# A change to a kernel

A Trainium2 kernel in Tile for eight cores. Each change is traced through the code before it is run; then its result is given, and at the end why.

## The inputs

From the reference program:

~~~python
D_MODEL = 1024
BATCH = 1
SEQ = 256
DEPTH = 4
CHUNK = 64
N_MIXERS = 3
N_RET = (DEPTH + 2) // 3
N_CONV = (DEPTH + 1) // 3
N_SB = DEPTH // 3
RET_HEADS = 4
RET_DK = D_MODEL // RET_HEADS
RET_DV = 2 * D_MODEL // RET_HEADS
ROPE_BASE = 10000.0
CONV_WIDTH = 31
SB_HEADS = 16
SB_DH = D_MODEL // SB_HEADS
SB_BLOCK = 128
D_FF = 4 * D_MODEL
EPS = 1e-6
kernel_name = "hybrid_ret_conv_stickbreak_trunk"
_drawn_inputs = setup_float32
def setup_float32(seed: int = 0) -> dict:
    key = jax.random.key(0)
    ks = iter(jax.random.split(key, 32))
    f32 = jnp.float32
    def nrm(shape, scale):
        return jax.random.normal(next(ks), shape, f32) * scale
    def gain(shape):
        return 1.0 + 0.02 * jax.random.normal(next(ks), shape, f32)
    D = D_MODEL
    return {
        "x": jax.random.normal(next(ks), (BATCH, SEQ, D), f32),
        "norm_mix": gain((DEPTH, D)),
        "norm_ffn": gain((DEPTH, D)),
        "ret_w_in": nrm((N_RET, D, 6 * D), D ** -0.5),
        "ret_q_norm": gain((N_RET, RET_DK)),
        "ret_k_norm": gain((N_RET, RET_DK)),
        "ret_gn_w": gain((N_RET, 2 * D)),
        "ret_gn_b": nrm((N_RET, 2 * D), 0.01),
        "ret_w_out": nrm((N_RET, 2 * D, D), (2 * D) ** -0.5),
        "conv_pw1_w": nrm((N_CONV, D, 2 * D), D ** -0.5),
        "conv_pw1_b": nrm((N_CONV, 2 * D), 0.01),
        "conv_dw_w": nrm((N_CONV, CONV_WIDTH, D), CONV_WIDTH ** -0.5),
        "conv_dw_b": nrm((N_CONV, D), 0.01),
        "conv_ln_w": gain((N_CONV, D)),
        "conv_ln_b": nrm((N_CONV, D), 0.01),
        "conv_pw2_w": nrm((N_CONV, D, D), D ** -0.5),
        "conv_pw2_b": nrm((N_CONV, D), 0.01),
        "sb_w_in": nrm((N_SB, D, 3 * D), D ** -0.5),
        "sb_q_norm": gain((N_SB, SB_DH)),
        "sb_k_norm": gain((N_SB, SB_DH)),
        "sb_w_out": nrm((N_SB, D, D), D ** -0.5),
        "ffn_w1": nrm((DEPTH, D, D_FF), D ** -0.5),
        "ffn_w2": nrm((DEPTH, D_FF, D), D_FF ** -0.5),
        "final_norm": gain((D,)),
    }
def setup_float32(seed=0):
    import zlib
    import numpy as np
    out = dict(_drawn_inputs(seed))
    spreads = {}
    factors = {'ret_q_norm': 3.941,
     'ret_k_norm': 3.81,
     'ret_gn_w': 3.886,
     'ret_gn_b': 7.832,
     'conv_pw1_b': 8.0,
     'conv_dw_b': 5.859,
     'conv_ln_w': 5.426,
     'conv_ln_b': 8.0,
     'conv_pw2_b': 7.444,
     'sb_q_norm': 28.374,
     'sb_k_norm': 27.884,
     'final_norm': 8.431}
    for name, (base, spread) in spreads.items():
        noise = np.random.default_rng([zlib.crc32(name.encode()), seed]).standard_normal(out[name].shape)
        drawn = base * np.exp(spread * noise) if base else spread * noise
        out[name] = __import__('jax').numpy.asarray(drawn.astype(out[name].dtype))
    for name, factor in factors.items():
        out[name] = (out[name] * factor).astype(out[name].dtype)
    return out
def setup_inputs():
    return {k: jnp.asarray(v).astype(jnp.bfloat16) for k, v in setup_float32(0).items()}
~~~

## The kernel

This version passes the check below. Parts that the changes do not touch are left out, as marked.

~~~python
import numpy as np
import ml_dtypes
from concourse import mybir
import concourse.bass as bass
AX = ("core_a", "core_b", "hbm")
AF = mybir.ActivationFunctionType
ALU = mybir.AluOpType
F32 = mybir.dt.float32
F16 = mybir.dt.float16
BF = mybir.dt.bfloat16
EPS = 1e-6
T = 128
ALLCORES = [list(range(8))]
def input_shard_spec():
    return {
        "norm_ffn": (None, AX),
        "final_norm": (AX,),
        "ret_gn_w": (None, AX),
        "ret_gn_b": (None, AX),
        "ret_w_out": (None, AX, None),
        "conv_dw_w": (None, None, AX),
        "conv_dw_b": (None, AX),
# ... lines 23 to 30 left out
def _consts():
# ... lines 32 to 37 left out
    cb = np.concatenate([i128, neg, blk], 1).astype(ml_dtypes.bfloat16)
# ... lines 39 to 44 left out
    for r in range(8):
        lg = np.log(1.0 - 2.0 ** (-5.0 - (r // 2)))
        D = np.exp(lg * np.abs(idx[:, None] - idx[None, :])) * ((idx[:, None] // 64) <= (idx[None, :] // 64)) / 16.0
# ... lines 48 to 50 left out
def kernel(tc, ins, outs):
    nc = tc.nc
    out = outs[0]
    V, S, G, PE = nc.vector, nc.scalar, nc.gpsimd, nc.tensor
    S.preload_act_table_set("natural_log_exp_and_others")
    cb_np, ch_np, dec_np, idf_np = _consts()
    cb_d = nc.inline_tensor(cb_np, "c_bf")
    ch_d = nc.inline_tensor(ch_np, "c_fh")
    dec_d = nc.inline_tensor(dec_np, "c_dec")
    idf_d = nc.inline_tensor(idf_np, "c_idf")
    pid = nc.partition_id()
    head = pid // 2
    from contextlib import ExitStack
    with ExitStack() as es:
        wp = es.enter_context(tc.sbuf_pool(name="wp", bufs=1))
        cp = es.enter_context(tc.sbuf_pool(name="cp", bufs=1))
        xp = es.enter_context(tc.sbuf_pool(name="xp", bufs=1))
        tp = es.enter_context(tc.sbuf_pool(name="tp", bufs=2))
        pp = es.enter_context(tc.psum_pool(name="pp", bufs=1))
        def ps_mm(name):
            return pp.tile([128, 512], F32, name=name, tag="mm", bufs=5)
        def ps_sm(name):
            return pp.tile([128, 512], F32, name=name, tag="sm", bufs=3)
        def tmp(shape, dt, name, tag, bufs=2):
            return tp.tile(shape, dt, name=name, tag=tag, bufs=bufs)
        x_d = ins["x"]
        paced = []
        def dma(o, i, pace=0):
            d = nc.sync.dma_start(out=o, in_=i)
            if pace and len(paced) >= pace:
                tc.add_manual_dep(
                    d.ins,
                    paced[-pace].ins.name,
                    mybir.DependencyInfo(mybir.DependencyClass.Sync, mybir.DependencyReason.DATA),
                    reason="bound the loads in flight",
                )
            paced.append(d)
            return d
        def wload(shape, src, name, tag=None, bufs=1, pieces=1, pace=0):
            t = wp.tile(shape, BF, name=name, tag=tag or name, bufs=bufs)
            k = shape[1]
            for p in range(pieces):
                a, b = p * k // pieces, (p + 1) * k // pieces
                dma(t[:, a:b, :], src[:, a:b, :], pace)
            return t
        def kp(ap):
            return ap.rearrange("(k p) n -> p k n", p=128)
        W = {}
        def ld_ret(j, n, pace=0):
            wi = ins["ret_w_in"]
            if n == "o":
                src = kp(ins["ret_w_out"][j])
                W["o", j] = wload([128, 2, 1024], src, f"wo{j}", "wo", pieces=2, pace=pace)
                return
            if n == "v":
                t = wp.tile([128, 8, 512], BF, name=f"wv{j}", tag="wv", bufs=1)
                for h, off in enumerate((pid * 256 + 2048, head * 1024 + 2304 - pid * 256)):
                    for a in (0, 4):
                        dma(t[:, a : a + 4, h * 256 : h * 256 + 256], kp(wi[j, :, bass.ds(off, 256)])[:, a : a + 4, :], pace)
                W["v", j] = t
                return
            off = {"q": head * 256, "k": head * 256 + 1024, "g": pid * 256 + 4096}[n]
            W[n, j] = wload([128, 8, 256], kp(wi[j, :, bass.ds(off, 256)]), f"w{n}{j}", f"w{n}", pieces=2, pace=pace)
        def load_ffn(l, pace):
            W["1", l] = wload([128, 8, 512], kp(ins["ffn_w1"][l]), f"w1_{l}", "w1", bufs=3, pieces=8, pace=pace)
            W["2", l] = wload([128, 4, 1024], kp(ins["ffn_w2"][l]), f"w2_{l}", "w2", bufs=2, pieces=4, pace=pace)
        xin = [cp.tile([128, 1024], BF, name=f"xin{s}") for s in range(2)]
        cb = cp.tile([128, 384], BF, name="cb")
        ch = cp.tile([128, 640], F16, name="ch")
        vec_a = cp.tile([12, 128], BF, name="vec_a")
        xs_in = cp.tile([128, 2, 128], BF, name="xs_in")
        dec = cp.tile([128, 256], F32, name="dec")
        idf = cp.tile([128, 128], F32, name="idf")
        vec = cp.tile([24, 128], BF, name="vec")
        vec2 = cp.tile([40, 128], BF, name="vec2")
        dma(xin[0][:], x_d[0, 0:128, :])
        dma(cb[:], cb_d[:, :])
        dma(vec_a[0:8, :], ins["norm_mix"][0].rearrange("(a b) -> a b", b=128))
        dma(vec_a[8:10, :], ins["ret_q_norm"][0].rearrange("(a b) -> a b", b=128))
        dma(vec_a[10:12, :], ins["ret_k_norm"][0].rearrange("(a b) -> a b", b=128))
        dma(idf[:], idf_d[:, :])
        dma(ch[:], ch_d[:, :])
        dma(xin[1][:], x_d[0, 128:256, :])
        ld_ret(0, "k")
        ld_ret(0, "q")
        rows = [
            (0, 31, ins["conv_dw_w"][0]),
            (31, 32, ins["conv_pw1_b"][:, bass.ds(pid * 128, 128)]),
            (32, 33, ins["conv_pw1_b"][:, bass.ds(pid * 128 + 1024, 128)]),
            (33, 34, ins["conv_dw_b"][:, :]),
            (34, 35, ins["conv_ln_w"][:, :]),
            (35, 36, ins["conv_ln_b"][:, :]),
            (36, 37, ins["conv_pw2_b"][:, :]),
        ]
        for a, b, src in rows:
            dma(vec2[a:b, :], src)
        for i, nm in enumerate(("sb_q_norm", "sb_k_norm")):
            for hh in range(2):
                dma(vec2[37 + i : 38 + i, hh * 64 : hh * 64 + 64], ins[nm][:, :])
        ld_ret(0, "v")
        dma(dec[:], dec_d[bass.ds(pid * 128, 128), :])
        dma(xs_in[:], x_d[0, :, bass.ds(pid * 128, 128)].rearrange("(s p) c -> p s c", p=128))
        ld_ret(0, "g")
        for a, b, src in [
            (0, 4, ins["norm_mix"][:, bass.ds(pid * 128, 128)]),
            (4, 8, ins["norm_ffn"][:, :]),
            (8, 9, ins["final_norm"][:].rearrange("(a b) -> a b", a=1)),
            (9, 13, ins["ret_gn_w"][:, :].rearrange("j (a b) -> (j a) b", b=128)),
            (13, 17, ins["ret_gn_b"][:, :].rearrange("j (a b) -> (j a) b", b=128)),
            (17, 19, ins["ret_q_norm"][1].rearrange("(a b) -> a b", b=128)),
            (19, 21, ins["ret_k_norm"][1].rearrange("(a b) -> a b", b=128)),
        ]:
            dma(vec[a:b, :], src)
        ld_ret(0, "o")
        load_ffn(0, 3)
        wi = ins["conv_pw1_w"]
        W["cg"] = wload([128, 8, 128], kp(wi[0, :, bass.ds(pid * 128 + 1024, 128)]), "wcg", pieces=2, pace=3)
        W["ca"] = wload([128, 8, 128], kp(wi[0, :, bass.ds(pid * 128, 128)]), "wca", pieces=2, pace=3)
        W["c2"] = wload([128, 8, 128], kp(ins["conv_pw2_w"][0]), "wc2", pieces=2, pace=3)
        load_ffn(1, 3)
        wi = ins["sb_w_in"]
        for i, nm in enumerate("qkv"):
            W["s" + nm] = wload([128, 8, 128], kp(wi[0, :, bass.ds(pid * 128 + 1024 * i, 128)]), "ws" + nm, pieces=2, pace=3)
        W["so"] = wload([128, 1, 1024], kp(ins["sb_w_out"][0]), "wso", pace=3)
        load_ffn(2, 3)
        for n in "kqvgo":
            ld_ret(1, n, 3)
        load_ffn(3, 3)
        idb, neg, blk = cb[:, 0:128], cb[:, 128:256], cb[:, 256:384]
        idh = ch[:, 0:128]
        def const(shape, dt, val, name):
            t = cp.tile(shape, dt, name=name)
            G.memset(t[:], val)
            return t
        eps_t = const([128, 1], F32, EPS, "eps_t")
        one_t = const([128, 1], F32, 1.0, "one_t")
        o8 = const([8, 128], F32, 1.0 / 1024, "o8")
        onec = const([128, 1], BF, 1.0, "onec")
        onech = const([128, 1], F16, 1.0, "onech")
        c256 = const([128, 128], BF, 1.0 / 256, "c256")
        c512 = const([128, 128], BF, 1.0 / 512, "c512")
        k1024 = const([128, 128], F32, 1.0 / 1024, "k1024")
        ones_scan = const([128, 256], F32, 1.0, "ones_scan")
        hb = cp.tile([128, 30 + 256], F16, name="hb")
        G.memset(hb[:, 0:30], 0.0)
        def act(o, i, f, bias=0.0, scale=1.0):
            return S.activation(o, i, f, bias=bias, scale=scale)
        def bc2(ap, n):
            return ap.unsqueeze(1).to_broadcast([ap.shape[0], n, ap.shape[1]])
        vaT = cp.tile([128, 12], F32, name="vaT")
        pv = pp.tile([128, 12], BF, name="pv_a", tag="sm", bufs=3)
        PE.transpose(pv[:], vec_a[:], cb[0:12, 0:12])
        V.tensor_copy(vaT[:], pv[:])
        vT = cp.tile([128, 21], F32, name="vT")
        vT2 = cp.tile([128, 39], F32, name="vT2")
        def load_cols(dst, src, n, name):
            pv2 = pp.tile([128, n], BF, name=name, tag="sm", bufs=3)
            PE.transpose(pv2[:], src[0:n, :], cb[0:n, 0:n])
            V.tensor_copy(dst[:], pv2[:])
        def col(i):
            return vT[:, i : i + 1]
        def col2(i):
            return vT2[:, i : i + 1]
        def rot_tables(j):
            gq = [vaT[:, 8:9], vaT[:, 9:10]] if j == 0 else [col(17), col(18)]
            gk = [vaT[:, 10:11], vaT[:, 11:12]] if j == 0 else [col(19), col(20)]
            C = cp.tile([128, 4, 256], F16, name=f"rc{j}", tag="rc", bufs=1)
            Sn = cp.tile([128, 4, 256], F16, name=f"rs{j}", tag="rs", bufs=1)
            e = V
            for i, g in enumerate(gk + gq):
                e.tensor_scalar(C[:, i, :], ch[:, 128:384], g, None, ALU.mult)
                e.tensor_scalar(Sn[:, i, :], ch[:, 384:640], g, None, ALU.mult)
            return C, Sn
        every, part_r, ev = {}, {}, {}
        for s in range(2):
            eb_ = [xp.tile([128, 8, 128], F16, name=f"ev_{g}{s}") for g in range(2)]
            pb_ = [xp.tile([128, 8, 128], F16, name=f"pr_{g}{s}") for g in range(2)]
            sb_ = [xp.tile([8, 128], F32, name=f"st_{g}{s}") for g in range(2)]
# ... lines 229 to 231 left out
            every["c2", s] = xp.tile([128, 8, 128], F16, name=f"ev_c2{s}")
            for i, n in enumerate(["m0", "f0", "f1", "m2", "f2", "m3", "f3"]):
                part_r[n, s] = pb_[i % 2]
            ev["ln", s] = xp.tile([8, 256], F32, name=f"stl_{s}")
# ... lines 236 to 239 left out
        NL = 8
        pending = []
        def settle():
            slot, src = pending.pop(0)
            cc.wait_inc(cc.sems[n_sems + slot], G.remote_dma_broadcast_local_sem_inc, acquire_for_writing=[src[:]], block_collective=True)
        def bcast(dst, src, **kw):
            if len(pending) >= NL - 2:
                settle()
            i = n_sent[0]
            n_sent[0] += 1
            inc = cc.remote_dma_broadcast_einops(dst[:], src[:], remote_sem=cc.sems[i], local_sem=cc.sems[n_sems + i % NL], **kw)
            pending.append((i % NL, src))
            cc.wait_inc(cc.sems[i], inc, acquire=[dst[:]])
        def allgather(n, s, src):
            bcast(every[n, s], src, repeat="R p f -> S p R f")
            return every[n, s]
        def alltoall(n, s, src):
            bcast(part_r[n, s], src, rearrange="R p S f -> S p R f")
            return part_r[n, s]
        def rowgather(n, s, ps_row, m):
            st = tmp([1, m], F32, f"row_{n}{s}", f"row{m}", 3 if m == 128 else 2)
            act(st[:], ps_row, AF.Copy)
            bcast(ev[n, s], st, repeat="R p f -> S (R p) f")
            return ev[n, s]
        def rowbc(e, m, lhsT, name):
            p = ps_sm(name)
            PE.matmul(p[:, 0:m], lhsT, e[:], start=True, stop=True)
            return p
        def rsqrt(o, i, bias, scale, name):
            t = tmp(list(o.shape), F32, "ln_" + name, f"ln{o.shape[-1]}_{len(o.shape)}", 2)
            act(t[:], i, AF.Ln, bias=bias, scale=scale)
            act(o, t[:], AF.Exp, scale=-0.5)
        def sigmoid(x, shape, name):
            c = tmp(shape, F32, "sgc_" + name, f"sgc{len(shape)}", 2)
            act(c[:], x, AF.Exp, scale=-1.0)
            act(c[:], c[:], AF.Ln, bias=one_t[:])
            act(c[:], c[:], AF.Exp, scale=-1.0)
            return c
        X = [None, None]
        XP = [None, None]
        def set_pre(s, w, name, extra=None):
            xp_ = tmp([128, 128], F32, f"xpre_{name}{s}", f"xpre{s}", 2)
            if extra is None:
                V.tensor_scalar(xp_[:], X[s][:], w, None, ALU.mult)
            else:
                V.tensor_scalar(xp_[:], X[s][:], extra, w, ALU.add, ALU.mult)
            XP[s] = xp_
        def residual(s, ps_sum, w, name, bias=None):
            xw = tmp([128, 128], F16, f"xw_{name}{s}", f"xw{s}", 2)
            V.scalar_tensor_tensor(xw[:], ps_sum, w, XP[s][:], ALU.mult, ALU.add)
            e = allgather(name, s, xw)
            xn = tmp([128, 128], F32, f"x_{name}{s}", f"x{s}", 2)
            if bias is None:
                V.tensor_tensor(xn[:], ps_sum, X[s][:], ALU.add)
            else:
                V.scalar_tensor_tensor(xn[:], ps_sum, bias, X[s][:], ALU.add, ALU.add)
            X[s] = xn
            yield 0.5, 1.2
            sq = tmp([128, 128], BF, f"sq_{name}{s}", f"sq{s}", 2)
            act(sq[:], xn[:], AF.Square)
            pr = ps_sm(f"psq_{name}{s}")
            PE.matmul(pr[0:1, 0:128], onec[:], sq[:], start=True, stop=True)
            st = rowgather("x" + name, s, pr[0:1, 0:128], 128)
            HSTATE[s] = (e, st)
            yield 0.1, 0.9
        def norm_row(s, st, name, want_b=False, want_c=False):
            p = ps_sm(f"pms_{name}{s}")
            if isinstance(st, tuple):
                PE.matmul(p[:, 0:128], k1024[:], st[1][:], start=True, stop=True)
                c, c_scale = st[0][:], 1.0 / 1024
            else:
                PE.matmul(p[:, 0:128], o8[:], st[:], start=True, stop=True)
                if want_c:
                    PE.matmul(p[:, 128:129], st[:], o8[:, 0:1], start=True, stop=True)
                c, c_scale = p[:, 128:129], 1.0
            rb = tmp([128, 128], F32, f"rb_{name}{s}", f"rb{s}", 2)
            rsqrt(rb[:], p[:, 0:128], eps_t[:], 1.0, f"rb{name}{s}")
            eb = rc = vs = None
            if want_b:
                eb = tmp([128, 128], F32, f"eb_{name}{s}", f"eb{s}", 2)
                V.tensor_scalar(eb[:], p[:, 0:128], EPS, EPS, ALU.add, ALU.mult)
            if want_c:
                vs = tmp([128, 1], F32, f"vs_{name}{s}", f"vs{s}", 2)
                V.tensor_scalar(vs[:], c, c_scale, EPS, ALU.mult, ALU.add)
                rc = tmp([128, 1], F32, f"rc_{name}{s}", f"rcc{s}", 2)
                rsqrt(rc[:], vs[:], 0.0, 1.0, f"rc{name}{s}")
            return rb, eb, rc, vs
        def mm_k(po, lhs, rhs):
            n = len(lhs)
            for i in range(n):
                PE.matmul(po, lhs[i], rhs[i], start=(i == 0), stop=(i == n - 1))
        def sum_parts(pr, name):
            p = ps_sm(name)
            for r in range(8):
                PE.matmul(p[:, 0:128], idh, pr[:, r, :], start=(r == 0), stop=(r == 7))
            return p[:, 0:128]
        def out_proj(s, w, src_chunks, name, rows=None):
            rows = rows or list(range(len(src_chunks)))
            part = tmp([128, 8, 128], F16, f"part_{name}{s}", f"part{s}", 2)
            for hb_ in range(2):
                p = ps_mm(f"po_{name}{s}{hb_}")
                for m in range(4):
                    mb = hb_ * 4 + m
                    mm_k(p[:, m * 128 : (m + 1) * 128], [w[:, c, mb * 128 : (mb + 1) * 128] for c in rows], src_chunks)
                dst = part[:, hb_ * 4 : hb_ * 4 + 4, :].rearrange("p a b -> p (a b)")
                if hb_ == 0:
                    act(dst, p[:], AF.Copy)
                    yield 0.27 * len(rows), 0
                else:
                    act(dst[:, 0:256], p[:, 0:256], AF.Copy)
                    V.tensor_copy(dst[:, 256:512], p[:, 256:512])
            PR[s] = alltoall(name, s, part)
            yield 0.27 * len(rows), 2.6
        PR = [None, None]
        K2, VV, SKR, HSTATE = {}, {}, {}, {}
        def ret_layer(s, l, j, tabs, e, st):
            C, Sn = tabs
            nm = f"r{l}{s}"
            sl = slice(s * 128, (s + 1) * 128)
            kq = tp.tile([128, 4, 128], F16, name=f"kq_{nm}", tag=f"kq{s}", bufs=1)
            K2[l, s] = kq
            sq = tmp([128, 4, 128], BF, f"rsq_{nm}", "rsq", 2)
            for i, wn in enumerate(("k", "q")):
                pk = ps_mm(f"p{wn}_{nm}")
                for c in range(2):
                    mm_k(pk[:, c * 128 : (c + 1) * 128], [W[wn, j][:, k, c * 128 : (c + 1) * 128] for k in range(8)], [e[:, k, :] for k in range(8)])
# ... lines 366 to 382 left out
            v = tp.tile([128, 512], F16, name=f"v_{nm}", tag=f"v{s}", bufs=1)
# ... lines 384 to 389 left out
            skr = tp.tile([128, 1], F32, name=f"skr_{nm}", tag=f"skr{s}", bufs=1)
# ... lines 391 to 400 left out
            for sc in range(s + 1):
                kk = K2[l, sc]
                mm_k(psc[:, sc * 128 : (sc + 1) * 128], [kk[:, c, :] for c in range(2)], [kq[:, 2 + c, :] for c in range(2)])
            at = tmp([128, 2, 128], F16, f"at_{nm}", "at", 2)
            for sc in range(s + 1):
                d = dec[:, 0:128] if sc == s else dec[:, 128:256]
                V.scalar_tensor_tensor(at[:, sc, :], psc[:, sc * 128 : (sc + 1) * 128], SKR[l, sc][:], d, ALU.mult, ALU.mult)
            yield 0.25, 0
            pg = ps_mm(f"pg_{nm}")
            for c in range(2):
                mm_k(pg[:, c * 128 : (c + 1) * 128], [W["g", j][:, k, c * 128 : (c + 1) * 128] for k in range(8)], [e[:, k, :] for k in range(8)])
            yield 1.05, 0
            py = ps_mm(f"py_{nm}")
            for c in range(4):
                mm_k(py[:, c * 128 : (c + 1) * 128], [VV[l, sc][:, c * 128 : (c + 1) * 128] for sc in range(s + 1)], [at[:, sc, :] for sc in range(s + 1)])
            ysq = tmp([128, 4, 128], BF, f"ysq_{nm}", "ysq", 2)
            act(ysq[:].rearrange("p a b -> p (a b)"), py[:], AF.Square)
            gs = tmp([128, 2, 128], F32, f"gs_{nm}", "gs", 2)
            V.tensor_tensor(gs[:], pg[:, 0:256].rearrange("p (a b) -> p a b", a=2), bc2(rb[:], 2), ALU.mult)
            V.tensor_scalar(gs[:], gs[:], -80.0, None, ALU.max)
            sg = sigmoid(gs[:], [128, 2, 128], nm)
            V.tensor_tensor(sg[:], sg[:], gs[:], ALU.mult)
            ya = tmp([128, 2, 128], F32, f"ya_{nm}", "ya", 2)
            sgb = tmp([128, 2, 128], F16, f"sgb_{nm}", "sgb", 2)
            for c in range(2):
                V.scalar_tensor_tensor(ya[:, c, :], py[:, c * 128 : (c + 1) * 128], col(9 + 2 * j + c), sg[:, c, :], ALU.mult, ALU.mult)
                act(sgb[:, c, :], sg[:, c, :], AF.Copy, scale=col(13 + 2 * j + c))
            pst = ps_sm(f"pst_{nm}")
            PE.matmul(pst[:, 0:128], idf[:], epsb[:], start=True, stop=False)
            yield 0.5, 0.5
            for c in range(4):
                PE.matmul(pst[:, 0:128], c512[:], ysq[:, c, :], start=False, stop=(c == 3))
            rs = tmp([128, 128], F32, f"rs_{nm}", "rsg", 2)
            rsqrt(rs[:], pst[:, 0:128], 0.0, 1.0, f"gn{nm}")
            yg = tmp([128, 2, 128], F16, f"yg_{nm}", "yg", 2)
            V.tensor_tensor(yg[:], ya[:], bc2(rs[:], 2), ALU.mult)
            yield 0.3, 1.4
            yield from out_proj(s, W["o", j], [sgb[:, c, :] for c in range(2)] + [yg[:, c, :] for c in range(2)], f"m{l}", [0, 1, 0, 1])
            yield from residual(s, sum_parts(PR[s], f"psum_{nm}"), col(4 + l), f"f{l}")
        def ffn(s, l):
            e, st = HSTATE[s]
            nm = f"f{l}{s}"
            set_pre(s, col(l + 1) if l < 3 else col(8), nm)
            tt = tmp([128, 4, 128], F16, f"tt_{nm}", "tt", 2)
            rb = None
            for h2 in range(2):
                p = ps_mm(f"pz_{nm}{h2}")
                for m in range(2):
                    mb = h2 * 2 + m
                    mm_k(p[:, m * 128 : (m + 1) * 128], [W["1", l][:, k, mb * 128 : (mb + 1) * 128] for k in range(8)], [e[:, k, :] for k in range(8)])
                if h2 == 0:
                    rb = norm_row(s, st, f"f{l}")[0]
                u = tmp([128, 2, 128], F32, f"u_{nm}{h2}", "u", 2)
                V.scalar_tensor_tensor(u[:], p[:, 0:256].rearrange("p (a b) -> p a b", a=2), 0.0, bc2(rb[:], 2), ALU.max, ALU.mult)
                act(tt[:, h2 * 2 : h2 * 2 + 2, :], u[:], AF.Square)
            yield 2.3, 0.9
            yield from out_proj(s, W["2", l], [tt[:, c, :] for c in range(4)], f"f{l}")
            nxt, w = (f"m{l + 1}", col(l + 1)) if l < 3 else ("fin", col(8))
            yield from residual(s, sum_parts(PR[s], f"psum_{nm}"), w, nxt)
        def conv_layer(s, diag):
            e, st = HSTATE[s]
            nm = f"c{s}"
            set_pre(s, col(5), nm, extra=col2(36))
            pa = ps_mm(f"pag_{nm}")
            for i, wn in enumerate(("cg", "ca")):
                mm_k(pa[:, i * 128 : (i + 1) * 128], [W[wn][:, k, :] for k in range(8)], [e[:, k, :] for k in range(8)])
            rb = norm_row(s, st, "m1")[0]
            ag = tmp([128, 2, 128], F32, f"ag_{nm}", "agc", 2)
            V.tensor_tensor(ag[:], pa[:, 0:256].rearrange("p (a b) -> p a b", a=2), bc2(rb[:], 2), ALU.mult)
            gt = tmp([128, 128], F32, f"gt_{nm}", "gtc", 2)
            V.tensor_scalar(gt[:], ag[:, 0, :], col2(32), -80.0, ALU.add, ALU.max)
            sg = sigmoid(gt[:], [128, 128], nm)
            V.scalar_tensor_tensor(hb[:, 30 + s * 128 : 158 + s * 128], ag[:, 1, :], col2(31), sg[:], ALU.add, ALU.mult)
            yield 1.3, 2.2
            po = ps_mm(f"pcv_{nm}")
            mm_k(po[:, 0:128], [diag[:, t, :] for t in range(31)], [hb[:, s * 128 + t : s * 128 + t + 128] for t in range(31)])
            o16 = tmp([128, 128], F16, f"o16_{nm}", "o16", 2)
            osq = tmp([128, 128], BF, f"osq_{nm}", "osq", 2)
            V.tensor_scalar(o16[:], po[:, 0:128], col2(33), None, ALU.add)
            act(osq[:], po[:, 0:128], AF.Square, bias=col2(33))
            yield 2.0, 0.5
            pst = ps_sm(f"pst_{nm}")
            PE.matmul(pst[0:1, 0:128], onech[:], o16[:], start=True, stop=True)
            PE.matmul(pst[0:1, 128:256], onec[:], osq[:], start=True, stop=True)
            est = rowgather("ln", s, pst[0:1, 0:256], 256)
            yield 0.1, 1.6
            pm = rowbc(est, 256, o8[:], f"pln_{nm}")
            msq = tmp([128, 128], F32, f"msq_{nm}", "msq", 2)
            act(msq[:], pm[:, 0:128], AF.Square)
            V.tensor_tensor(msq[:], pm[:, 128:256], msq[:], ALU.subtract)
            V.tensor_scalar(msq[:], msq[:], 0.0, EPS, ALU.max, ALU.add)
            rs = tmp([128, 128], F32, f"rs_{nm}", "rsg", 2)
            rsqrt(rs[:], msq[:], 0.0, 1.0, f"ln{nm}")
            yn = tmp([128, 128], F32, f"yn_{nm}", "ync", 2)
            V.tensor_tensor(yn[:], o16[:], pm[:, 0:128], ALU.subtract)
            V.tensor_scalar(yn[:], yn[:], col2(34), None, ALU.mult)
            V.tensor_tensor(yn[:], yn[:], rs[:], ALU.mult)
            V.tensor_scalar(yn[:], yn[:], col2(35), -80.0, ALU.add, ALU.max)
            sg = sigmoid(yn[:], [128, 128], nm + "b")
            h2 = tmp([128, 128], F16, f"h2_{nm}", "h2", 2)
            V.tensor_tensor(h2[:], sg[:], yn[:], ALU.mult)
            e2 = allgather("c2", s, h2)
            yield 0.4, 5.5
            p = ps_sm(f"pw2_{nm}")
            mm_k(p[:, 0:128], [W["c2"][:, k, :] for k in range(8)], [e2[:, k, :] for k in range(8)])
            yield from residual(s, p[:, 0:128], col(5), "f1", bias=col2(36))
        SBK, SBV = {}, {}
        def sb_layer(s, gq):
# ... lines 509 to 520 left out
            v = tp.tile([128, 128], F16, name=f"sv_{nm}", tag=f"sv{s}", bufs=1)
# ... lines 522 to 529 left out
            kn = tp.tile([128, 128], F16, name=f"kn_{nm}", tag=f"kn{s}", bufs=1)
# ... lines 531 to 558 left out
            pt = pp.tile([128, 4, 128], F16, name=f"pt_{nm}", tag="sm", bufs=3)
# ... lines 560 to 565 left out
            y = tmp([128, 128], F16, f"sy_{nm}", "sy", 2)
            py = ps_sm(f"spy_{nm}")
            for h in range(2):
                hs = slice(h * 64, h * 64 + 64)
                mm_k(py[hs, 0:128], [SBV[sc][:, hs] for sc in range(s + 1)], [awt[:, h * 2 + sc, :] for sc in range(s + 1)])
            act(y[:], py[:, 0:128], AF.Copy)
            yield 0.2, 0.4
            yield from out_proj(s, W["so"], [y[:]], "m2")
            yield from residual(s, sum_parts(PR[s], f"psum_{nm}"), col(6), "f2")
        def embed(s):
            ss = tmp([128, 1], F32, f"ss{s}", "ss", 2)
            junk = tmp([128, 1024], BF, f"junk{s}", "b2k", 2)
            e = every["c2", s]
            for h2 in range(2):
                pt = pp.tile([128, 4, 128], BF, name=f"pt0{s}{h2}", tag="mm", bufs=5)
                for c in range(4):
                    PE.transpose(pt[:, c, :], xin[s][:, (h2 * 4 + c) * 128 : (h2 * 4 + c + 1) * 128], idb)
                for c in range(4):
                    cc_ = h2 * 4 + c
                    if c % 2 == 0:
                        V.tensor_scalar(e[:, cc_, :], pt[:, c, :], vaT[:, cc_ : cc_ + 1], None, ALU.mult)
                    else:
                        act(e[:, cc_, :], pt[:, c, :], AF.Copy, scale=vaT[:, cc_ : cc_ + 1])
            S.activation(junk[:], xin[s][:], AF.Square, accum_out=ss[:])
            dss = tmp([128, 128], F32, f"dss{s}", "dss", 2)
            V.tensor_scalar(dss[:], idf[:], ss[:], None, ALU.mult)
            return e, (ss, dss)
        def embed_x(s):
            px = pp.tile([128, 128], BF, name=f"px{s}", tag="sm", bufs=3)
            PE.transpose(px[:], xs_in[:, s, :], idb)
            x0 = tmp([128, 128], F32, f"x0{s}", f"x{s}", 2)
            V.tensor_copy(x0[:], px[:])
            X[s] = x0
            set_pre(s, col(4), f"e{s}")
        def final(s):
            e, st = HSTATE[s]
            ot = tmp([128, 1024], BF, f"ot{s}", "b2k", 2)
            pts = []
            for h2 in range(2):
                pt = pp.tile([128, 4, 128], F16, name=f"ptf{s}{h2}", tag="mm", bufs=5)
# ... lines 606 to 612 left out
            for h2 in range(2):
# ... lines 614 to 617 left out
                else:
                    act(dst, srcv, AF.Copy, scale=rc[:])
            nc.sync.dma_start(out=out[0, s * 128 : (s + 1) * 128, :], in_=ot[:])
        shared = {}
        def once(key, make):
            if key not in shared:
                shared[key] = make()
            return shared[key]
        def make_diag():
            diag = cp.tile([128, 31, 128], BF, name="diag")
            for t in range(0, 31, 8):
                m = min(8, 31 - t)
                G.tensor_tensor(diag[:, t : t + m, :], bc2(idb, m), vT2[:, t : t + m].unsqueeze(2).to_broadcast([128, m, 128]), ALU.mult)
            return diag
        def make_gq():
            gq = cp.tile([128, 1], F32, name="gq_sb")
            V.tensor_scalar(gq[:], col2(37), 0.125, None, ALU.mult)
            return gq
        def network(s):
            e, st = embed(s)
            tabs = once("rot0", lambda: rot_tables(0))
            yield 0.5, 1.0
            ret0 = ret_layer(s, 0, 0, tabs, e, st)
            for i in range(5):
                yield next(ret0)
                if i == 1:
                    once("cols2", lambda: load_cols(vT2, vec2, 39, "pv_c"))
                    once("diag", make_diag)
            once("cols", lambda: load_cols(vT, vec, 21, "pv_b"))
            embed_x(s)
            yield from ret0
            diag = shared["diag"]
            yield from ffn(s, 0)
            yield from conv_layer(s, diag)
            yield from ffn(s, 1)
            yield from sb_layer(s, once("gq", make_gq))
            tabs = once("rot1", lambda: rot_tables(1))
            yield from ffn(s, 2)
            set_pre(s, col(7), f"r3{s}")
            e, st = HSTATE[s]
            yield from ret_layer(s, 3, 1, tabs, e, st)
            yield from ffn(s, 3)
            final(s)
        with tc.manual_schedule(engines={mybir.EngineType.PE}):
            gens = {0: network(0), 1: network(1)}
            ready = {0: 0.0, 1: 2.5}
# ... lines 664 to 682 left out
~~~

## The check

Each version is built for the chip and then run in the instruction-level simulator with its race detector on. The run must end, and the outputs must be finite and agree with the reference within bounds. A version can fail by a data race, a semaphore race, a deadlock, NaN or inf, wrong values, a read of memory that it has not written, or a refusal by the build. The simulator fills memory that was never written with NaN and refuses most reads of bytes that still belong to an earlier tile. Tile gives a tile its slot at its first write; tiles of one tag take their slots in the order in which the code first writes them, while other ready work may be reordered; a deadlock over slots is found when the kernel is built. The race detector takes semaphore waits and drains, with what follows from them, as order. Queue order serves between TensorE's matmuls and transposes, except in the row-tile case below; on another engine it does not order a compute instruction's write after an earlier compute instruction's read, whatever the distance. It also counts as data races, when nothing orders them, two engines on one PSUM bank and 32-partition quadrant, reads included; two matmuls from different row tiles of one tiling mode into one bank and quadrant; and two Pool instructions in which different Q7 cores both read or both write the same 16 partitions, the cores being counted from each operand's start partition. A wait on an engine's compute instruction covers its earlier compute instructions. Most reads of SBUF or PSUM bytes last written under another tensor's name are refused, padding included.

## Change 1, to the kernel above

~~~diff
--- before.py
+++ after.py
@@ -75,8 +75,8 @@
             return tp.tile(shape, dt, name=name, tag=tag, bufs=bufs)
         x_d = ins["x"]
         paced = []
-        def dma(o, i, pace=0):
-            d = nc.sync.dma_start(out=o, in_=i)
+        def dma(o, i, pace=0, eng=None):
+            d = (eng or nc.sync).dma_start(out=o, in_=i)
             if pace and len(paced) >= pace:
                 tc.add_manual_dep(
                     d.ins,
@@ -89,6 +89,12 @@
         def wload(shape, src, name, tag=None, bufs=1, pieces=1, pace=0):
             t = wp.tile(shape, BF, name=name, tag=tag or name, bufs=bufs)
             k = shape[1]
+            if pieces > k:
+                n2 = shape[2] * k // pieces
+                for a in range(k):
+                    for c in range(0, shape[2], n2):
+                        dma(t[:, a, c : c + n2], src[:, a, c : c + n2], pace)
+                return t
             for p in range(pieces):
                 a, b = p * k // pieces, (p + 1) * k // pieces
                 dma(t[:, a:b, :], src[:, a:b, :], pace)
@@ -100,65 +106,52 @@
             wi = ins["ret_w_in"]
             if n == "o":
                 src = kp(ins["ret_w_out"][j])
-                W["o", j] = wload([128, 2, 1024], src, f"wo{j}", "wo", pieces=2, pace=pace)
+                W["o", j] = wload([128, 2, 1024], src, f"wo{j}", "wo", pieces=4 if pace else 2, pace=pace)
                 return
             if n == "v":
                 t = wp.tile([128, 8, 512], BF, name=f"wv{j}", tag="wv", bufs=1)
                 for h, off in enumerate((pid * 256 + 2048, head * 1024 + 2304 - pid * 256)):
-                    for a in (0, 4):
-                        dma(t[:, a : a + 4, h * 256 : h * 256 + 256], kp(wi[j, :, bass.ds(off, 256)])[:, a : a + 4, :], pace)
+                    m = 2 if pace else 4
+                    for a in range(0, 8, m):
+                        dma(t[:, a : a + m, h * 256 : h * 256 + 256], kp(wi[j, :, bass.ds(off, 256)])[:, a : a + m, :], pace)
                 W["v", j] = t
                 return
             off = {"q": head * 256, "k": head * 256 + 1024, "g": pid * 256 + 4096}[n]
-            W[n, j] = wload([128, 8, 256], kp(wi[j, :, bass.ds(off, 256)]), f"w{n}{j}", f"w{n}", pieces=2, pace=pace)
+            W[n, j] = wload([128, 8, 256], kp(wi[j, :, bass.ds(off, 256)]), f"w{n}{j}", f"w{n}", pieces=4 if pace else 2, pace=pace)
         def load_ffn(l, pace):
             W["1", l] = wload([128, 8, 512], kp(ins["ffn_w1"][l]), f"w1_{l}", "w1", bufs=3, pieces=8, pace=pace)
-            W["2", l] = wload([128, 4, 1024], kp(ins["ffn_w2"][l]), f"w2_{l}", "w2", bufs=2, pieces=4, pace=pace)
+            W["2", l] = wload([128, 4, 1024], kp(ins["ffn_w2"][l]), f"w2_{l}", "w2", bufs=2, pieces=8, pace=pace)
         xin = [cp.tile([128, 1024], BF, name=f"xin{s}") for s in range(2)]
         cb = cp.tile([128, 384], BF, name="cb")
         ch = cp.tile([128, 640], F16, name="ch")
-        vec_a = cp.tile([12, 128], BF, name="vec_a")
+        vec_a = cp.tile([16, 128], BF, name="vec_a")
         xs_in = cp.tile([128, 2, 128], BF, name="xs_in")
         dec = cp.tile([128, 256], F32, name="dec")
         idf = cp.tile([128, 128], F32, name="idf")
-        vec = cp.tile([24, 128], BF, name="vec")
-        vec2 = cp.tile([40, 128], BF, name="vec2")
+        vec = cp.tile([17, 128], BF, name="vec")
+        vec2 = cp.tile([8, 128], BF, name="vec2")
+        vec3 = cp.tile([31, 128], BF, name="vec3")
         dma(xin[0][:], x_d[0, 0:128, :])
-        dma(cb[:], cb_d[:, :])
-        dma(vec_a[0:8, :], ins["norm_mix"][0].rearrange("(a b) -> a b", b=128))
-        dma(vec_a[8:10, :], ins["ret_q_norm"][0].rearrange("(a b) -> a b", b=128))
-        dma(vec_a[10:12, :], ins["ret_k_norm"][0].rearrange("(a b) -> a b", b=128))
-        dma(idf[:], idf_d[:, :])
+        dma(cb[:], cb_d[:, :], eng=S)
+        dma(vec_a[0:8, :], ins["norm_mix"][0].rearrange("(a b) -> a b", b=128), eng=S)
+        dma(vec_a[8:12, :], ins["ret_q_norm"][:, :].rearrange("j (a b) -> (j a) b", b=128), eng=S)
+        dma(vec_a[12:16, :], ins["ret_k_norm"][:, :].rearrange("j (a b) -> (j a) b", b=128), eng=S)
+        dma(idf[:], idf_d[:, :], eng=S)
+        ld_ret(0, "k")
         dma(ch[:], ch_d[:, :])
+        ld_ret(0, "q")
         dma(xin[1][:], x_d[0, 128:256, :])
-        ld_ret(0, "k")
-        ld_ret(0, "q")
-        rows = [
-            (0, 31, ins["conv_dw_w"][0]),
-            (31, 32, ins["conv_pw1_b"][:, bass.ds(pid * 128, 128)]),
-            (32, 33, ins["conv_pw1_b"][:, bass.ds(pid * 128 + 1024, 128)]),
-            (33, 34, ins["conv_dw_b"][:, :]),
-            (34, 35, ins["conv_ln_w"][:, :]),
-            (35, 36, ins["conv_ln_b"][:, :]),
-            (36, 37, ins["conv_pw2_b"][:, :]),
-        ]
-        for a, b, src in rows:
-            dma(vec2[a:b, :], src)
-        for i, nm in enumerate(("sb_q_norm", "sb_k_norm")):
-            for hh in range(2):
-                dma(vec2[37 + i : 38 + i, hh * 64 : hh * 64 + 64], ins[nm][:, :])
         ld_ret(0, "v")
         dma(dec[:], dec_d[bass.ds(pid * 128, 128), :])
         dma(xs_in[:], x_d[0, :, bass.ds(pid * 128, 128)].rearrange("(s p) c -> p s c", p=128))
         ld_ret(0, "g")
+        dma(vec3[:], ins["conv_dw_w"][0])
         for a, b, src in [
             (0, 4, ins["norm_mix"][:, bass.ds(pid * 128, 128)]),
             (4, 8, ins["norm_ffn"][:, :]),
             (8, 9, ins["final_norm"][:].rearrange("(a b) -> a b", a=1)),
             (9, 13, ins["ret_gn_w"][:, :].rearrange("j (a b) -> (j a) b", b=128)),
             (13, 17, ins["ret_gn_b"][:, :].rearrange("j (a b) -> (j a) b", b=128)),
-            (17, 19, ins["ret_q_norm"][1].rearrange("(a b) -> a b", b=128)),
-            (19, 21, ins["ret_k_norm"][1].rearrange("(a b) -> a b", b=128)),
         ]:
             dma(vec[a:b, :], src)
         ld_ret(0, "o")
@@ -167,6 +160,17 @@
         W["cg"] = wload([128, 8, 128], kp(wi[0, :, bass.ds(pid * 128 + 1024, 128)]), "wcg", pieces=2, pace=3)
         W["ca"] = wload([128, 8, 128], kp(wi[0, :, bass.ds(pid * 128, 128)]), "wca", pieces=2, pace=3)
         W["c2"] = wload([128, 8, 128], kp(ins["conv_pw2_w"][0]), "wc2", pieces=2, pace=3)
+        dma(vec2[0:2, :], ins["conv_pw1_b"][0].rearrange("(h c) -> h c", h=2)[:, bass.ds(pid * 128, 128)])
+        for a, src in [
+            (2, ins["conv_dw_b"][:, :]),
+            (3, ins["conv_ln_w"][:, :]),
+            (4, ins["conv_ln_b"][:, :]),
+            (5, ins["conv_pw2_b"][:, :]),
+            (6, ins["sb_q_norm"][:, :].unsqueeze(1).to_broadcast([1, 2, 64])),
+            (7, ins["sb_k_norm"][:, :].unsqueeze(1).to_broadcast([1, 2, 64])),
+        ]:
+            dst = vec2[a : a + 1, :]
+            dma(dst if a < 6 else dst.rearrange("p (a b) -> p a b", a=2), src)
         load_ffn(1, 3)
         wi = ins["sb_w_in"]
         for i, nm in enumerate("qkv"):
@@ -197,12 +201,13 @@
             return S.activation(o, i, f, bias=bias, scale=scale)
         def bc2(ap, n):
             return ap.unsqueeze(1).to_broadcast([ap.shape[0], n, ap.shape[1]])
-        vaT = cp.tile([128, 12], F32, name="vaT")
-        pv = pp.tile([128, 12], BF, name="pv_a", tag="sm", bufs=3)
-        PE.transpose(pv[:], vec_a[:], cb[0:12, 0:12])
+        vaT = cp.tile([128, 16], F32, name="vaT")
+        pv = pp.tile([128, 16], BF, name="pv_a", tag="sm", bufs=3)
+        PE.transpose(pv[:], vec_a[:], cb[0:16, 0:16])
         V.tensor_copy(vaT[:], pv[:])
-        vT = cp.tile([128, 21], F32, name="vT")
-        vT2 = cp.tile([128, 39], F32, name="vT2")
+        vT = cp.tile([128, 17], F32, name="vT")
+        vT2 = cp.tile([128, 8], F32, name="vT2")
+        vT3 = cp.tile([128, 31], F32, name="vT3")
         def load_cols(dst, src, n, name):
             pv2 = pp.tile([128, n], BF, name=name, tag="sm", bufs=3)
             PE.transpose(pv2[:], src[0:n, :], cb[0:n, 0:n])
@@ -210,10 +215,10 @@
         def col(i):
             return vT[:, i : i + 1]
         def col2(i):
-            return vT2[:, i : i + 1]
+            return vT2[:, i - 31 : i - 30]
         def rot_tables(j):
-            gq = [vaT[:, 8:9], vaT[:, 9:10]] if j == 0 else [col(17), col(18)]
-            gk = [vaT[:, 10:11], vaT[:, 11:12]] if j == 0 else [col(19), col(20)]
+            gq = [vaT[:, 8 + 2 * j + c : 9 + 2 * j + c] for c in range(2)]
+            gk = [vaT[:, 12 + 2 * j + c : 13 + 2 * j + c] for c in range(2)]
             C = cp.tile([128, 4, 256], F16, name=f"rc{j}", tag="rc", bufs=1)
             Sn = cp.tile([128, 4, 256], F16, name=f"rs{j}", tag="rs", bufs=1)
             e = V
@@ -333,23 +338,22 @@
             for r in range(8):
                 PE.matmul(p[:, 0:128], idh, pr[:, r, :], start=(r == 0), stop=(r == 7))
             return p[:, 0:128]
-        def out_proj(s, w, src_chunks, name, rows=None):
-            rows = rows or list(range(len(src_chunks)))
-            part = tmp([128, 8, 128], F16, f"part_{name}{s}", f"part{s}", 2)
-            for hb_ in range(2):
-                p = ps_mm(f"po_{name}{s}{hb_}")
-                for m in range(4):
-                    mb = hb_ * 4 + m
-                    mm_k(p[:, m * 128 : (m + 1) * 128], [w[:, c, mb * 128 : (mb + 1) * 128] for c in rows], src_chunks)
-                dst = part[:, hb_ * 4 : hb_ * 4 + 4, :].rearrange("p a b -> p (a b)")
-                if hb_ == 0:
-                    act(dst, p[:], AF.Copy)
-                    yield 0.27 * len(rows), 0
+        def out_proj(s, w, src_chunks, name):
+            part = tmp([128, 8, 128], F16, f"part_{name}{s}", f"part{s}", 1)
+            for i, (m0, m1) in enumerate(((0, 4), (4, 6), (6, 8))):
+                p = ps_mm(f"po_{name}{s}{i}")
+                n = (m1 - m0) * 128
+                for m in range(m0, m1):
+                    mm_k(p[:, (m - m0) * 128 : (m - m0 + 1) * 128], [w[:, c, m * 128 : (m + 1) * 128] for c in range(len(src_chunks))], src_chunks)
+                dst = part[:, m0:m1, :].rearrange("p a b -> p (a b)")
+                if i == 1:
+                    V.tensor_copy(dst, p[:, 0:n])
                 else:
-                    act(dst[:, 0:256], p[:, 0:256], AF.Copy)
-                    V.tensor_copy(dst[:, 256:512], p[:, 256:512])
+                    act(dst, p[:, 0:n], AF.Copy)
+                if i == 0:
+                    yield 0.27 * len(src_chunks), 0
             PR[s] = alltoall(name, s, part)
-            yield 0.27 * len(rows), 2.6
+            yield 0.27 * len(src_chunks), 2.6
         PR = [None, None]
         K2, VV, SKR, HSTATE = {}, {}, {}, {}
         def ret_layer(s, l, j, tabs, e, st):
@@ -410,18 +414,23 @@
             for c in range(2):
                 mm_k(pg[:, c * 128 : (c + 1) * 128], [W["g", j][:, k, c * 128 : (c + 1) * 128] for k in range(8)], [e[:, k, :] for k in range(8)])
             yield 1.05, 0
-            py = ps_mm(f"py_{nm}")
-            for c in range(4):
-                mm_k(py[:, c * 128 : (c + 1) * 128], [VV[l, sc][:, c * 128 : (c + 1) * 128] for sc in range(s + 1)], [at[:, sc, :] for sc in range(s + 1)])
+            pys = []
             ysq = tmp([128, 4, 128], BF, f"ysq_{nm}", "ysq", 2)
-            act(ysq[:].rearrange("p a b -> p (a b)"), py[:], AF.Square)
+            for h in range(2):
+                py = ps_mm(f"py_{nm}{h}")
+                for c in range(2):
+                    c0 = (h * 2 + c) * 128
+                    mm_k(py[:, c * 128 : (c + 1) * 128], [VV[l, sc][:, c0 : c0 + 128] for sc in range(s + 1)], [at[:, sc, :] for sc in range(s + 1)])
+                act(ysq[:, 2 * h : 2 * h + 2, :].rearrange("p a b -> p (a b)"), py[:, 0:256], AF.Square)
+                pys.append(py)
+            py = pys[0]
             gs = tmp([128, 2, 128], F32, f"gs_{nm}", "gs", 2)
             V.tensor_tensor(gs[:], pg[:, 0:256].rearrange("p (a b) -> p a b", a=2), bc2(rb[:], 2), ALU.mult)
             V.tensor_scalar(gs[:], gs[:], -80.0, None, ALU.max)
             sg = sigmoid(gs[:], [128, 2, 128], nm)
             V.tensor_tensor(sg[:], sg[:], gs[:], ALU.mult)
             ya = tmp([128, 2, 128], F32, f"ya_{nm}", "ya", 2)
-            sgb = tmp([128, 2, 128], F16, f"sgb_{nm}", "sgb", 2)
+            sgb = tmp([128, 2, 128], F32, f"sgb_{nm}", "sgb", 2)
             for c in range(2):
                 V.scalar_tensor_tensor(ya[:, c, :], py[:, c * 128 : (c + 1) * 128], col(9 + 2 * j + c), sg[:, c, :], ALU.mult, ALU.mult)
                 act(sgb[:, c, :], sg[:, c, :], AF.Copy, scale=col(13 + 2 * j + c))
@@ -433,9 +442,11 @@
             rs = tmp([128, 128], F32, f"rs_{nm}", "rsg", 2)
             rsqrt(rs[:], pst[:, 0:128], 0.0, 1.0, f"gn{nm}")
             yg = tmp([128, 2, 128], F16, f"yg_{nm}", "yg", 2)
-            V.tensor_tensor(yg[:], ya[:], bc2(rs[:], 2), ALU.mult)
+            for c in range(2):
+                V.tensor_tensor(ya[:, c, :], ya[:, c, :], rs[:], ALU.mult)
+                V.tensor_tensor(yg[:, c, :], ya[:, c, :], sgb[:, c, :], ALU.add)
             yield 0.3, 1.4
-            yield from out_proj(s, W["o", j], [sgb[:, c, :] for c in range(2)] + [yg[:, c, :] for c in range(2)], f"m{l}", [0, 1, 0, 1])
+            yield from out_proj(s, W["o", j], [yg[:, c, :] for c in range(2)], f"m{l}")
             yield from residual(s, sum_parts(PR[s], f"psum_{nm}"), col(4 + l), f"f{l}")
         def ffn(s, l):
             e, st = HSTATE[s]
@@ -461,16 +472,17 @@
             e, st = HSTATE[s]
             nm = f"c{s}"
             set_pre(s, col(5), nm, extra=col2(36))
-            pa = ps_mm(f"pag_{nm}")
+            pa = [ps_mm(f"pa{wn}_{nm}") for wn in ("cg", "ca")]
             for i, wn in enumerate(("cg", "ca")):
-                mm_k(pa[:, i * 128 : (i + 1) * 128], [W[wn][:, k, :] for k in range(8)], [e[:, k, :] for k in range(8)])
+                mm_k(pa[i][:, 0:128], [W[wn][:, k, :] for k in range(8)], [e[:, k, :] for k in range(8)])
             rb = norm_row(s, st, "m1")[0]
-            ag = tmp([128, 2, 128], F32, f"ag_{nm}", "agc", 2)
-            V.tensor_tensor(ag[:], pa[:, 0:256].rearrange("p (a b) -> p a b", a=2), bc2(rb[:], 2), ALU.mult)
             gt = tmp([128, 128], F32, f"gt_{nm}", "gtc", 2)
-            V.tensor_scalar(gt[:], ag[:, 0, :], col2(32), -80.0, ALU.add, ALU.max)
+            V.tensor_tensor(gt[:], pa[0][:, 0:128], rb[:], ALU.mult)
+            V.tensor_scalar(gt[:], gt[:], col2(32), -80.0, ALU.add, ALU.max)
             sg = sigmoid(gt[:], [128, 128], nm)
-            V.scalar_tensor_tensor(hb[:, 30 + s * 128 : 158 + s * 128], ag[:, 1, :], col2(31), sg[:], ALU.add, ALU.mult)
+            ag = tmp([128, 128], F32, f"ag_{nm}", "agc", 1)
+            V.tensor_tensor(ag[:], pa[1][:, 0:128], rb[:], ALU.mult)
+            V.scalar_tensor_tensor(hb[:, 30 + s * 128 : 158 + s * 128], ag[:], col2(31), sg[:], ALU.add, ALU.mult)
             yield 1.3, 2.2
             po = ps_mm(f"pcv_{nm}")
             mm_k(po[:, 0:128], [diag[:, t, :] for t in range(31)], [hb[:, s * 128 + t : s * 128 + t + 128] for t in range(31)])
@@ -575,17 +587,16 @@
         def embed(s):
             ss = tmp([128, 1], F32, f"ss{s}", "ss", 2)
             junk = tmp([128, 1024], BF, f"junk{s}", "b2k", 2)
-            e = every["c2", s]
+            e = cp.tile([128, 8, 128], F16, name=f"e0{s}")
             for h2 in range(2):
                 pt = pp.tile([128, 4, 128], BF, name=f"pt0{s}{h2}", tag="mm", bufs=5)
                 for c in range(4):
                     PE.transpose(pt[:, c, :], xin[s][:, (h2 * 4 + c) * 128 : (h2 * 4 + c + 1) * 128], idb)
-                for c in range(4):
-                    cc_ = h2 * 4 + c
-                    if c % 2 == 0:
-                        V.tensor_scalar(e[:, cc_, :], pt[:, c, :], vaT[:, cc_ : cc_ + 1], None, ALU.mult)
-                    else:
-                        act(e[:, cc_, :], pt[:, c, :], AF.Copy, scale=vaT[:, cc_ : cc_ + 1])
+                if h2 == 0:
+                    V.tensor_tensor(e[:, 0:4, :], pt[:], vaT[:, 0:4].unsqueeze(2).to_broadcast([128, 4, 128]), ALU.mult)
+                else:
+                    for c in range(4):
+                        act(e[:, 4 + c, :], pt[:, c, :], AF.Copy, scale=vaT[:, 4 + c : 5 + c])
             S.activation(junk[:], xin[s][:], AF.Square, accum_out=ss[:])
             dss = tmp([128, 128], F32, f"dss{s}", "dss", 2)
             V.tensor_scalar(dss[:], idf[:], ss[:], None, ALU.mult)
@@ -627,7 +638,7 @@
             diag = cp.tile([128, 31, 128], BF, name="diag")
             for t in range(0, 31, 8):
                 m = min(8, 31 - t)
-                G.tensor_tensor(diag[:, t : t + m, :], bc2(idb, m), vT2[:, t : t + m].unsqueeze(2).to_broadcast([128, m, 128]), ALU.mult)
+                G.tensor_tensor(diag[:, t : t + m, :], bc2(idb, m), vT3[:, t : t + m].unsqueeze(2).to_broadcast([128, m, 128]), ALU.mult)
             return diag
         def make_gq():
             gq = cp.tile([128, 1], F32, name="gq_sb")
@@ -640,14 +651,14 @@
             ret0 = ret_layer(s, 0, 0, tabs, e, st)
             for i in range(5):
                 yield next(ret0)
-                if i == 1:
-                    once("cols2", lambda: load_cols(vT2, vec2, 39, "pv_c"))
-                    once("diag", make_diag)
-            once("cols", lambda: load_cols(vT, vec, 21, "pv_b"))
+            once("cols3", lambda: load_cols(vT3, vec3, 31, "pv_d"))
+            once("diag", make_diag)
+            once("cols", lambda: load_cols(vT, vec, 17, "pv_b"))
             embed_x(s)
             yield from ret0
             diag = shared["diag"]
             yield from ffn(s, 0)
+            once("cols2", lambda: load_cols(vT2, vec2, 8, "pv_c"))
             yield from conv_layer(s, diag)
             yield from ffn(s, 1)
             yield from sb_layer(s, once("gq", make_gq))
~~~

### Trace

1. The hunks in diff order.
 - `dma` gains `eng`. `wload` gains a `pieces > k` branch.
 - `ld_ret` and `load_ffn` cut paced loads into more pieces.
 - `vec_a` becomes 16 rows, `vec` 17, `vec2` 8, and `vec3` is a new 31-row tile. The first small loads go to the ACT queue. The `vec2` loads move behind `wc2`.
 - `vaT` [128,16], `vT` [128,17], `vT2` [128,8], `vT3` [128,31]. `col2` subtracts 31. `rot_tables` is re-indexed.
 - `out_proj`: three PSUM tiles (tag "mm"), no `rows`, and `part{s}` goes from 2 slots to 1.
 - `ret_layer`: `py` becomes two "mm" tiles, `sgb` becomes F32, and the sum is made before the projection.
 - `conv_layer`: `pa` becomes two "mm" tiles, and `ag` is half size with one slot.
 - `embed`: a new `e0{s}` tile replaces `every["c2", s]`, with one broadcast multiply.
 - `make_diag` reads `vT3`. The `cols3` call is new, and the `diag` and `cols2` calls move.

2. Does the `pieces > k` branch cover every byte? For `w2`, k=4 and pieces=8, so `n2 = 1024*4//8 = 512`. The writes are a=0 with c=0,512, up to a=3 with c=0,512: eight pieces, all 4×1024 columns. For the paced `wo`, k=2 and pieces=4 also give 512 and four writes. `w1` has 8 pieces on k=8 and takes the old loop. `wv` with m=2 runs a=0,2,4,6 for two halves, which covers 8×512. Tile tracks readers of each piece.

3. Can pacing lock? `paced[-pace]` is always an earlier DMA. The seven `vec2` loads join the list without a pace, and their tile has one generation, so they wait for no slot. Paced loads that wait for a weight slot (`w1_3` behind `w1_0`) stand after them. The ACT queue is an HWDGE issuer in the Trainium skill's DMA page, and plain copies are legal there.

4. Row maps. `vec_a` rows 8:12 take `ret_q_norm` as (j a), so row 8+2j+c is mixer j, half c; rows 12:16 hold the k gains the same way. `rot_tables(1)` reads 10, 11 and 14, 15, all written before the one transpose. `col2(31)` is row 0: `conv_pw1_b[0]` as (h=2, c=1024) sliced at `pid*128`, which equals the old row 31. `col2(32)` is row 1, offset 1024+pid*128, the gate. Then 33 to 36 map to rows 2 to 5 (dw bias, ln w, ln b, pw2 b), and 37 and 38 to rows 6 and 7, where the [1,2,64] broadcast source fills two 64-wide halves. A DMA source may repeat elements. `vec` keeps rows 0 to 16, and columns 17 to 20 have no printed reader left.

5. Who writes the columns before their readers? `cols3` then `diag` run after five steps of `ret0`, before `conv_layer`. `diag` slices end at t=24, m=7, so column 31 is never passed. `cols2` precedes `conv_layer`, whose `extra=col2(36)` is the first printed use; `make_gq` is later. `cols` keeps its place relative to `ya`.

6. Transposes with 31 and 17 columns have an odd count of 2-byte elements. The Trainium skill's PSUM page says the last unpaired slot is completed with zero, so the half-word after element 30 becomes zero. That half-word is in the tile's own padded bank, and `V.tensor_copy(dst[:], pv2[:])` reads only n columns. Closed.

7. `embed`: `V.tensor_tensor(e[:, 0:4, :], pt[:], vaT[:, 0:4]...)` has one PSUM input and one SBUF input, within the PSUM page's limit of one PSUM tensor input. The second bank goes to ACT alone. `e0{s}` gets chunks 0 to 3 from V and 4 to 7 from ACT, so all eight are written under its own name. `every["c2", s]` is now written only by `allgather("c2", ...)`.

8. The retention algebra. Before: w0·sgb0 + w1·sgb1 + w0·yg0 + w1·yg1. Now `yg = ya*rs + sgb`, then w0·yg0 + w1·yg1. These agree. `py = pys[0]` holds v columns 0 to 255, the same ones `ya` read. `ysq` halves 0:2 and 2:4 come from both tiles, so `c512` still sums 512 columns. `pst` still has its `epsb` start matmul and four more.

9. Do the "mm" slots (5) lock? Here `pg`, `py0` and `py1` are live together, each freed by ACT or V work traced in the same step, and none of that work waits for a later matmul. `po` 0, 1, 2 are freed by ACT, V, ACT. In conv, `pa[1]` is held until V multiplies it into `ag`, which needs `rb` from `norm_row`, issued just after. No printed line makes a release wait on a later "mm" tile. Each `po` tile is its own bank, so in `out_proj` V and ACT drain different banks.

10. `part{s}` with one slot. Is it rewritten while a send still reads it? The send's reader is closed by `settle`, with `acquire_for_writing=[src[:]]`, which makes the settle an access of the old tile. The new tile's first write waits for that release, so there is no race.

11. Can that wait become a cycle? `bcast` settles when six are pending, so send j is settled inside call j+6. With the streams alternating: part s0 = 0, part s1 = 1, xw 2 and 3, rows 4 and 5, next part s0 = 6. The settle of 0 therefore stands in call 6, behind the acts that write the new part in code order. With two slots the reuse came at 12, well past it.

12. Step 11 shows that a Pool wait traced after the acts must be scheduled before them. Its operands are the old `part` and a local semaphore, and nothing in it reads the new part. It stands before send 6 inside `bcast`, so Pool order does not put it behind a send that needs the new part. Other ready work may be reordered, so this closes for a distance of six or more. Matmuls keep flowing too: `po` 0 holds one "mm" slot while stream 1 issues its `psq` and row.

13. Could the distance be five, so that the settle stands behind a send of the new part? From the yields, one part-to-part stretch of stream 0 is about 2.6+0.5+1.2+0.1+0.9+2.3+0.9+1.1+1.1 ≈ 10.7. Stream 1 starts 2.5 behind and needs its part, xw and row within that, about 2.5+4.3. That leaves margin, and conv adds sends. The picker loop is left out, so this stays a residual risk.

14. `agc` with one slot: written and read on V within one step, so stream 1 waits for stream 0's V read, which waits on nothing of stream 1. Space: e0 +4096, sgb +1024, vec3 +256, vT3 +124, vaT +16, against part −4096, agc −1536, vT −16, vT2 −124. That is about −256 bytes per partition, so no growth.

15. `out_proj` bytes: m ranges 0:4, 4:6, 6:8 fill all eight blocks. `w` chunk counts match the sources: 2 for `wo`, 4 for `w2`, 1 for `wso`. PSUM `p[:, 0:n]` uses n=512, 256, 256.

16. Forecast: the values and row maps agree and no unwritten read appears. The riskiest new access is the first write of a `part{s}` in its single slot. It is closed by `settle` standing before the send in `bcast` and depending only on the old part. A slot deadlock found by the build is the leading alternative; a pass is more likely.

Verdict before the run: it passes the check (chance of passing: 69 in 100).

### Result

The version deadlocked.

~~~text
concourse.bass_interp.DeadlockException: Deadlock detected!
Tile part_m31_2421 (needed by I-2431, InstActivation from kernel.py::201) is waiting for a slot of tag 'part1' of pool 'tp' (bufs=1); all of that tag's slots are held by part_f21_1996.
If the tiles on a line above must be live at the same time, raise bufs= for their tag or give some of them another tag.
Core 0, ins I-2445, InstRemoteDMABroadcastHostgenTriggerAnt from kernel.py::255 deadlocked waiting for instruction I-2431, InstActivation from kernel.py::201 to complete in instruction I-2445
Core 0, ins I-2445, InstRemoteDMABroadcastHostgenTriggerAnt from kernel.py::255 deadlocked waiting for instruction I-2443, InstActivation from kernel.py::201 to complete in instruction I-2445
Core 0, ins I-2445, InstRemoteDMABroadcastHostgenTriggerAnt from kernel.py::255 deadlocked waiting for instruction I-2437, InstTensorCopy from kernel.py::350 to complete in instruction I-2445
Core 0, ins I-2446, InstRemoteWaitInc from kernel.py::257 deadlocked waiting for instruction I-2445, InstRemoteDMABroadcastHostgenTriggerAnt from kernel.py::255 to complete in instruction I-2446
Core 0, ins I-2458, InstRemoteWaitInc from kernel.py::249 deadlocked waiting for instruction I-2446, InstRemoteWaitInc from kernel.py::257 to start in instruction I-2458
Core 0, ins I-2459, InstRemoteDMABroadcastHostgenTriggerAnt from kernel.py::255 deadlocked waiting for instruction I-2458, InstRemoteWaitInc from kernel.py::249 to start in instruction I-2459
Core 0, ins I-2460, InstRemoteWaitInc from kernel.py::257 deadlocked waiting for instruction I-2459, InstRemoteDMABroadcastHostgenTriggerAnt from kernel.py::255 to complete in instruction I-2460
Core 0, ins I-2464, InstMatmult from kernel.py::339 deadlocked waiting for instruction I-2446, InstRemoteWaitInc from kernel.py::257 to complete in instruction I-2464
Core 0, ins I-2465, InstMatmult from kernel.py::339 deadlocked waiting for instruction I-2446, InstRemoteWaitInc from kernels/ti
~~~

## Trying a fix

Step 13 found it: `part_m31` waits in tag `part1` for `part_f21`; settle I-2458 stands behind part send I-2445, so at most four sends lay between the two parts. The old part must be settled before the new one's writes, whatever the interleaving; a second slot would cost space.

~~~diff
--- before.py
+++ after.py
@@ -339,6 +339,10 @@
                 PE.matmul(p[:, 0:128], idh, pr[:, r, :], start=(r == 0), stop=(r == 7))
             return p[:, 0:128]
+        PT = [None, None]
         def out_proj(s, w, src_chunks, name):
+            while any(src is PT[s] for _, src in pending):
+                settle()
             part = tmp([128, 8, 128], F16, f"part_{name}{s}", f"part{s}", 1)
+            PT[s] = part
             for i, (m0, m1) in enumerate(((0, 4), (4, 6), (6, 8))):
                 p = ps_mm(f"po_{name}{s}{i}")
~~~

The loop places the old part's settle before the new part's first write and send, so the slot's release depends only on earlier sends, at any distance. `pending` stays first in, first out, and each local slot is settled sooner than before. No SBUF is added. The left-out end of the kernel likely drains `pending` by its length; a fixed count there, or a fault hidden behind this deadlock, is the remaining risk. A pass is likelier. Chance of passing: 77 in 100.

The patched version passed the check.

The run confirms that the deadlock is gone with one slot kept per stream; it was not a run on a chip. The patch cures the fault. In exchange, `settle` can now hold later sends on Pool before six are pending. The forecast's "each local slot is settled sooner than before" is too wide: each is settled no later than before, and some at the same call. The try guessed at the drain in the left-out end.

## Why change 1 failed

A source is given back only by `settle`, whose `wait_inc` declares `acquire_for_writing=[src[:]]`, and without a further line that settle is traced only inside a `bcast` that finds `NL - 2`, six, sends outstanding. A slot reused sooner is freed behind a send that needs it. Before the change two slots protected these lines: a stream's own part, `xw` and row, sent twice, already make six.

On a chip. The build stops while the instructions are being ordered, so no program exists and nothing reaches a chip.

The trace in hindsight. Step 13 asked the right question and answered it wrongly. It assumed that stream 1 contributes its part, xw and row between two parts of stream 0, and it weighed only `part0`.

For stream 1, the stretch from `part_f21` to `part_m31` holds three sends of its own in the printed lines, the first part counted: part, `xw` and row. Six are reached only if stream 0 adds three more. The trace computed an order from the yields and called the rest margin; the printed `NL - 2` and the three sends per stretch already showed that one slot depends on the other stream's progress.

Step 12 holds as written, since it limits itself to "a distance of six or more"; step 13 then failed to secure that distance. Step 10 holds: it speaks only of the race. Step 16 named a slot deadlock as the leading alternative, but its sentence that the first write of the part "is closed by `settle` standing before the send in `bcast`" is false for the failing version: the settle that frees the old part stands behind the new part's send. The patched version puts that settle before the new part's first write.

To carry over. When a change cuts the slots of a tile that is a send source, count the sends from that of one tile up to, but not including, that of the tile that takes over its slot. Unless the release is traced explicitly before the new tile's send, the count must reach the number outstanding at which the release is traced, here six. Count another stream's sends only where the order of the trace is known to place them there.
